# A change to a kernel

A Trainium2 kernel in Tile. Each change is traced through the code before it is run; then its result is given, and at the end why.

## The inputs

From the reference program:

~~~python
D_MODEL = 1024
BATCH = 1
SEQ = 1024
DEPTH = 1
HEAD_DIM = 64
GRID_W = 64
NA_HEADS = 8
NA_KH_MAX = 8
NA_KW = 16
NA_QCB = NA_KW
NA_SPAN = 2 * NA_KW
SW_HEADS = 8
SW_KV_HEADS = 2
SW_WINDOW = 128
SW_BLOCK = 128
T5_BUCKETS = 32
T5_MAX_DIST = 128
FFN_HIDDEN = -(-8 * D_MODEL // (3 * 256)) * 256
A_W = NA_HEADS * HEAD_DIM
B_QW = SW_HEADS * HEAD_DIM
B_KVW = SW_KV_HEADS * HEAD_DIM
IN_WIDTHS = [A_W, A_W, A_W, B_QW, B_KVW, B_KVW, D_MODEL, D_MODEL]
IN_WIDTH = sum(IN_WIDTHS)
IN_SPLITS = list(np.cumsum(IN_WIDTHS)[:-1])
RMS_EPS = 1e-6
NEG_INF = -1e30
kernel_name = "hybrid_natten_swa_gated_encoder_block"
_drawn_inputs = setup_inputs
def setup_inputs(seed: int = 0) -> dict:
    key = jax.random.key(seed)
    ks = jax.random.split(key, 18)
    f32 = jnp.float32
    def w(k, shape, fan_in):
        return jax.random.normal(k, shape, f32) * fan_in ** -0.5
    def gain(k, shape):
        return 1.0 + 0.05 * jax.random.normal(k, shape, f32)
    return {
        "x": jax.random.normal(ks[0], (BATCH, SEQ, D_MODEL), f32),
        "norm_mix": gain(ks[1], (DEPTH, D_MODEL)),
        "w_in": w(ks[2], (DEPTH, D_MODEL, IN_WIDTH), D_MODEL),
        "q_norm_a": gain(ks[3], (DEPTH, HEAD_DIM)),
        "k_norm_a": gain(ks[4], (DEPTH, HEAD_DIM)),
        "rpb_a": 0.1 * jax.random.normal(ks[5], (DEPTH, 2 * NA_KH_MAX - 1, 2 * NA_KW - 1, NA_HEADS), f32),
        "q_norm_b": gain(ks[6], (DEPTH, HEAD_DIM)),
        "k_norm_b": gain(ks[7], (DEPTH, HEAD_DIM)),
        "sink_b": 1.0 + 0.5 * jax.random.normal(ks[8], (DEPTH, SW_HEADS), f32),
        "t5_table": 0.1 * jax.random.normal(ks[9], (T5_BUCKETS, SW_HEADS), f32),
        "w_branch_a": w(ks[10], (DEPTH, A_W, D_MODEL), A_W),
        "w_branch_b": w(ks[11], (DEPTH, B_QW, D_MODEL), B_QW),
        "w_out": w(ks[12], (DEPTH, D_MODEL, D_MODEL), D_MODEL),
        "norm_ffn": gain(ks[13], (DEPTH, D_MODEL)),
        "w_gate": w(ks[14], (DEPTH, D_MODEL, FFN_HIDDEN), D_MODEL),
        "w_up": w(ks[15], (DEPTH, D_MODEL, FFN_HIDDEN), D_MODEL),
        "w_down": w(ks[16], (DEPTH, FFN_HIDDEN, D_MODEL), FFN_HIDDEN),
    }
def setup_inputs(seed=0):
    import zlib
    import numpy as np
    out = dict(_drawn_inputs(seed))
    spreads = {}
    factors = {'norm_mix': 5.489,
     'q_norm_a': 8.0,
     'k_norm_a': 8.0,
     'rpb_a': 6.878,
     'q_norm_b': 8.0,
     'k_norm_b': 8.0,
     'sink_b': 8.0,
     't5_table': 8.0,
     'norm_ffn': 6.508}
    for name, (base, spread) in spreads.items():
        noise = np.random.default_rng([zlib.crc32(name.encode()), seed]).standard_normal(out[name].shape)
        drawn = base * np.exp(spread * noise) if base else spread * noise
        out[name] = __import__('jax').numpy.asarray(drawn.astype(out[name].dtype))
    for name, factor in factors.items():
        out[name] = (out[name] * factor).astype(out[name].dtype)
    return out
~~~

## The kernel

This version passes the check below. Parts that the changes do not touch are left out, as marked.

~~~python
from contextlib import ExitStack
import numpy as np
import concourse.bass as bass
import concourse.tile as tile
from concourse import mybir
from concourse.masks import make_identity
from concourse._compat import with_exitstack
F32 = mybir.dt.float32
F32R = mybir.dt.float32r
AF = mybir.ActivationFunctionType
ALU = mybir.AluOpType
AX = mybir.AxisListType
T = 1024
D = 1024
FFN = 2816
HD = 64
NEG = -1e30
EPS = 1e-6
@with_exitstack
def block_kernel(ctx, tc, x, xt, small, w_in, rpb, t5, w_ba, w_bb, w_out, w_gate, w_up, w_down,
                 onehot, swmask, namask, out):
    nc = tc.nc
    P = 128
    cst = ctx.enter_context(tc.tile_pool(name="cst", bufs=1))
    big = ctx.enter_context(tc.tile_pool(name="big", bufs=1))
    wp = ctx.enter_context(tc.tile_pool(name="wp", bufs=1))
    psp = ctx.enter_context(tc.tile_pool(name="psp", bufs=1, space=bass.MemoryType.PSUM))
    drp = ctx.enter_context(tc.tile_pool(name="drp", bufs=1, space=bass.MemoryType.DRAM))
    ctx.enter_context(tc.manual_schedule(engines={mybir.EngineType.PE}))
    BANKS = {"pj": 3, "s": 2, "t": 2, "o": 1}
    RING = ("pj", "pj", "s", "s", "t", "t", "pj", "o")
    def bank(tag, name):
        return psp.tile([P, 512], F32, tag=tag, name=name, bufs=BANKS[tag])
    def f(ap):
        return ap.bitcast(F32)
    def split(hi, lo, src, eng=None, scale=None):
        if scale is None:
            nc.scalar.copy(hi, src)
            (eng or nc.vector).tensor_tensor(lo, src, f(hi), ALU.subtract)
        else:
            nc.scalar.activation(hi, src, AF.Copy, scale=scale)
            nc.vector.scalar_tensor_tensor(lo, src, scale, f(hi), op0=ALU.mult, op1=ALU.subtract)
    NWU = 8
    def w_hi(name):
        return wp.tile([P, 512], F32R, tag="whi", name=name + "h", bufs=NWU)
    def w_lo(name):
        return wp.tile([P, 512], F32R, tag="wlo", name=name + "l", bufs=NWU)
    def w_stage(name):
        return wp.tile([P, 1024], F32, tag="wst", name=name + "s", bufs=2)
    def slot_u(nm, dt=F32):
        return big.tile([P, T], dt, tag="U", name=nm, bufs=8)
    def slot_v(nm, dt=F32):
        return big.tile([P, T], dt, tag="V", name=nm, bufs=8)
    def operand(tag, nm):
        z = big.tile([P, 2, 512], F32R, tag=tag, name=nm, bufs=16 if tag == "H" else 8)
        return z[:, 0, :], z[:, 1, :]
    def half_cols(h):
        return slice(h * 512, h * 512 + 512)
    def tok(t):
        return slice(t * P, (t + 1) * P)
    ident = cst.tile([P, P], F32, name="ident")
    make_identity(nc, ident)
    mhalf = cst.tile([P, 8], F32, name="mhalf")
    nc.gpsimd.memset(mhalf, -0.5)
    cols = cst.tile([P, 28], F32, name="cols")
    gmix = cols[:, 0:8]
# ... lines 67 to 70 left out
    def rsqrt_mean(dst, ss, n, width):
        nc.gpsimd.tensor_scalar(dst, ss, 1.0 / n, EPS, op0=ALU.mult, op1=ALU.add)
        nc.gpsimd.tensor_tensor(dst, dst, mhalf[:, :width], ALU.pow)
    ones = cst.tile([P, P], F32, name="ones")
# ... lines 75 to 78 left out
    rows_rs = cst.tile([P, 8], F32, name="rows_rs")
    rows_eps = cst.tile([P, 8], F32, name="rows_eps")
    wide_rs = [cst.tile([P, 512], F32, name=f"wide_rs{c}") for c in range(2)]
    def load_x(c, j, kk=None):
        r = slice(256 * j, 256 * j + 256) if kk is None else tok(2 * j + kk)
        dst = xts[c][j] if kk is None else xts[c][j][:, kk:kk + 1, :]
        nc.sync.dma_start(dst, xt[r, half_cols(c)].rearrange("(k p) t -> p k t", p=P))
    def feature(k, c):
        split(*h[k][c], xts[c][k // 2][:, k % 2, :], scale=gmix[:, k:k + 1])
    rows = {}
    def load_rows(t):
        rows[t] = slot_u(f"rows{t}")
        nc.sync.dma_start(rows[t], x[tok(t), :])
    def row_norm(c):
        d = slice(4 * c, 4 * c + 4)
        for t in range(4 * c, 4 * c + 4):
            nc.scalar.activation(rows[t], rows[t], AF.Square, accum_out=rows_rs[:, t:t + 1])
        nc.gpsimd.tensor_scalar(rows_rs[:, d], rows_rs[:, d], 1.0 / D, EPS, op0=ALU.mult, op1=ALU.add)
        nc.gpsimd.tensor_scalar(rows_eps[:, d], rows_rs[:, d], EPS, 1.0, op0=ALU.mult, op1=ALU.mult)
        nc.gpsimd.tensor_tensor(rows_rs[:, d], rows_rs[:, d], mhalf[:, 0:4], ALU.pow)
    def wide_norm(c, ps):
        dg = slot_u(f"diag{c}")[:, :512]
        for j in range(4):
            nc.vector.tensor_scalar_mul(dg[:, tok(j)], ident, rows_rs[:, 4 * c + j:4 * c + j + 1])
        for j in range(4):
            nc.tensor.matmul(ps[:, tok(j)], ones, dg[:, tok(j)], start=True, stop=True)
        nc.scalar.copy(wide_rs[c], ps)
    def load_small():
        nc.scalar.dma_start(cols, small)
        nc.vector.tensor_scalar_mul(nsink, nsink, -1.0)
        for b in "ab":
            nc.vector.tensor_scalar_mul(gq[b], gq[b], HD ** -0.5)
    warm = cst.tile([P, 1], F32, name="warm")
# ... lines 112 to 114 left out
    o_dram = drp.tile([8 * P, T], F32, name="o_dram")
    swe = drp.tile([8, 512], F32, name="swe")
    nae = drp.tile([64, 744], F32, name="nae")
    g_dram = drp.tile([32 * P, 512], F32, name="g_dram")
    y_dram = drp.tile([9 * P, 512], F32, name="y_dram")
    x1_dram = drp.tile([D, T], F32, name="x1_dram")
    f_dram = drp.tile([18 * P, 512], F32, name="f_dram")
    u_dram = drp.tile([77 * P, 512], F32, name="u_dram")
    vnat = drp.tile([2 * T, HD], F32, name="vnat")
    order = [("na", 0), ("sw", 0), ("na", 1), ("sw", 1), ("na", 2), ("na", 3)]
    def group_columns(kind, idx):
        if kind == "na":
            return ((128 * idx, 128), (512 + 128 * idx, 128), (1024 + 128 * idx, 128)), 2, 2
        return ((1536 + 256 * idx, 256), (2048 + 64 * idx, 64), (2176 + 64 * idx, 64)), 4, 1
    class GroupWeights:
        def __init__(self, gi, spare=()):
            self.gi, self.spare = gi, spare
            self.ranges = group_columns(*order[gi])[0]
            self.st, self.his, self.los = [], [], []
        def load(self, u):
            st = (self.spare[u - 2] if self.spare and u > 1 else w_stage(f"wg{self.gi}_{u}"))[:, :768]
            st = st.rearrange("p (k c) -> p k c", k=2)
            c0 = 0
            for off, w in self.ranges:
                nc.sync.dma_start(st[:, :, c0:c0 + w],
                                  w_in[0, u * 256:(u + 1) * 256, off:off + w].rearrange("(k p) c -> p k c", p=P))
                c0 += w
            self.st.append(st)
        def split(self, k):
            hi, lo = w_hi(f"wg{self.gi}_{k}"), w_lo(f"wg{self.gi}_{k}")
            split(hi[:, :384], lo[:, :384], self.st[k // 2][:, k % 2, :], nc.gpsimd if k % 2 and self.gi > 1 else nc.vector)
            self.his.append(hi)
            self.los.append(lo)
        def all(self):
            for u in range(4):
                self.load(u)
                self.split(2 * u)
                self.split(2 * u + 1)
            return self
    groups = {}
    ready = set()
    att = {}
    def pop(pending):
        if pending:
            pending.pop(0)()
            if len(pending) == 1:
                pending.pop(0)()
    def projection(gi, weights, pending, after=None):
# ... lines 163 to 165 left out
        _, nq, nk = group_columns(kind, idx)
# ... lines 167 to 175 left out
        def layout(s0):
            sw = kind == "sw"
            def rev_put(z, own, oth, src, g):
                if sw:
                    def to(z, rows):
                        return z[rows, :].rearrange("p (b r h x) -> p b r h x", b=8, r=2, h=2)[:, :, :, 1 - s0 // 4, :]
                    src = src.rearrange("p (b r x) -> p b r x", b=8, r=2)[:, :, ::-1, ::-1]
                else:
                    def to(z, rows):
                        return z[rows, s0 * P:(s0 + 4) * P].rearrange("p (b x) -> p b x", b=4)
                    src = src.rearrange("p (b x) -> p b x", b=4)[:, :, ::-1]
                nc.scalar.activation(to(z, own), src, AF.Copy, scale=g)
                nc.vector.scalar_tensor_tensor(to(z, oth), src, g, f(to(z, own)), op0=ALU.mult, op1=ALU.subtract)
            def spot(tp, rows, j):
                return tp[rows, :].rearrange("p (r s c) -> p s r c", s=4, r=16)[:, j] if sw else tp[rows, tok(j)]
            def rows16(z):
                return z.rearrange("p (r x) -> p r x", r=16) if sw else z
            def put(z, rows):
                if not sw:
                    return z[rows, s0 * P:(s0 + 4) * P]
                return z[rows, :].rearrange("p (r h x) -> p r h x", r=16, h=2)[:, :, s0 // 4, :]
            def put_both(z, own, oth, src, g):
                nc.scalar.activation(put(z, own), rows16(src), AF.Copy, scale=g)
                nc.vector.scalar_tensor_tensor(put(z, oth), rows16(src), g, f(put(z, own)),
                                               op0=ALU.mult, op1=ALU.subtract)
            def pair(p_):
                tq = bank("pj", f"tq{gi}_{s0}_{p_}")
                for j in range(4):
                    nc.tensor.transpose(spot(tq, slice(0, P), j), qns[s0 + j][:, tok(p_)], ident)
                for e in range(2):
                    own, oth = slice(e * HD, e * HD + HD), slice(HD - e * HD, 2 * HD - e * HD)
                    rev_put(q[2 * p_ + e], own, oth, tq[own, :], gq[b][own, :])
            def keys():
                tk = bank("pj" if gi else "o", f"tk{gi}_{s0}")
                for j in range(4):
                    nc.tensor.transpose(spot(tk, slice(0, nk * HD), j), qns[s0 + j][:, nq * HD:nqk], ident)
                for e in range(nk):
                    own, oth = slice(e * HD, e * HD + HD), slice(HD - e * HD, 2 * HD - e * HD)
                    put_both(k1[e], own, oth, tk[own, :], gk[b][own, :])
                    for c in ([slice(0, T)] if s0 and kind == "sw" else
                              [slice(s0 * P, s0 * P + 512)] if kind == "na" else []):
                        nc.sync.dma_start(f(k2[e][oth, c]), f(k1[e][own, c]))
                        nc.sync.dma_start(f(k2[e][own, c]), f(k1[e][oth, c]))
            def done():
                if s0 == 4:
                    if late_v:
                        split(v[0][:, :, 0, :], v[0][:, :, 1, :], late_v.pop())
                    ready.add(gi)
            return [keys] + [lambda p_=p_: pair(p_) for p_ in range(nq // 2)] + [done]
        def multiply(ps, t, k):
            lh, ll = (z[:, tok(t % 4)] for z in h[k][t // 4])
            nc.tensor.matmul(ps[:, :384], lh, his[k][:, :384], start=(k == 0), stop=False)
            nc.tensor.matmul(ps[:, :384], lh, los[k][:, :384], start=False, stop=False)
            nc.tensor.matmul(ps[:, :384], ll, his[k][:, :384], start=False, stop=(k == 7))
        def finish(tiles):
            norms = {}
            for t, ps in tiles:
                ss = norms[t] = ap.tile([P, 8], F32, tag="ss", name=f"ss{gi}_{t}", bufs=4)
                qn = ap.tile([P, 320], F32, tag="qn", name=f"qn{gi}_{t}", bufs=5)
# ... lines 235 to 241 left out
            for t, ps in tiles:
# ... lines 243 to 249 left out
                else:
                    vs = ap.tile([P, HD], F32, tag="vs", name=f"vs{gi}_{t}", bufs=2)
# ... lines 252 to 284 left out
        for t in range(8):
            ps = bank("pj", f"pj{gi}_{t}")
            for k in range(8):
# ... lines 288 to 292 left out
                if after and t == 7 and k:
                    after.split(k - 1)
                    if k in (2, 4):
                        after.load(k // 2 + 1)
                if gi == 1 and t in (2, 3) and k == 7:
                    wide_norm(t - 2, bank("pj", f"wide{t}"))
                yield 0.489
            pending += finish([(t, ps)])
            if after and t == 7:
                after.split(7)
    def load_units(nm, src, n):
        st = w_stage(nm).rearrange("p (k c) -> p k c", c=P)
        nc.sync.dma_start(st[:, :n, :], src.rearrange("(k p) c -> p k c", p=P))
        blocks = []
        for u in range(n // 4):
            hi, lo = w_hi(f"{nm}_{u}"), w_lo(f"{nm}_{u}")
            split(hi, lo, st[:, 4 * u:4 * u + 4, :].rearrange("p k c -> p (k c)"))
            blocks += [(hi[:, tok(kk)], lo[:, tok(kk)]) for kk in range(4)]
        return blocks
    def product(ps, blocks, moving):
        n = len(blocks)
        for k, ((wh, wl), (mh, ml)) in enumerate(zip(blocks, moving)):
            nc.tensor.matmul(ps, wh, mh, start=(k == 0), stop=False)
            nc.tensor.matmul(ps, wh, ml, start=False, stop=False)
            nc.tensor.matmul(ps, wl, mh, start=False, stop=(k == n - 1))
            yield 0.648
    def run(gen):
        for _ in gen:
            pass
    def gate_weights(br, d):
        off = (2304, 3328)[br] + d * P
        return load_units(f"wg{br}{d}", w_in[0, :, off:off + P], 8)
    def gate_rows(d, br, half):
        row = (4 * d + 2 * br + half) * P
        return g_dram[row:row + P, :]
    def plain_gate(d, br, wg, step=None):
        for half in range(2):
            pg = bank("pj", f"pg{d}_{br}_{half}")
            for k, cost in enumerate(product(pg, wg, [h[k][half] for k in range(8)])):
                if step:
                    step(half, k)
                yield cost
            raw = wp.tile([P, 512], F32, tag=("whi", "wlo")[half], name=f"graw{d}_{br}_{half}", bufs=NWU)
            nc.vector.tensor_mul(raw, pg, wide_rs[half])
            nc.sync.dma_start(gate_rows(d, br, half), raw)
    def filler(pending):
        for gi in range(1, len(order)):
            for i, cost in enumerate(projection(gi, weights[gi], pending, weights.get(gi + 1))):
                if gi == len(order) - 1 and i == 58:
                    wg = gate_weights(1, 0)
                yield cost
        todo = [(0, 1), (1, 1), (0, 0), (1, 0)]
        for i, (d, br) in enumerate(todo[:3]):
            def step(half, k):
                if (half, k) == (0, 7):
                    step.next = gate_weights(*todo[i + 1][::-1])
                if (half, k) in ((0, 6), (1, 3), (2, 1)):
                    pop(pending)
            yield from plain_gate(d, br, wg, step)
            wg = step.next
        last_gate.append(wg)
    last_gate = []
    pending = []
    spare = {0: [slot_u("wst2"), slot_u("wst3")], 1: [slot_v("wst4"), slot_v("wst5")]}
    weights = {gi: GroupWeights(gi, spare.get(gi, ())) for gi in range(len(order))}
    idle = bank("o", "idle")
    for i in range(26):
        nc.tensor.transpose(idle[:, tok(i % 4)], ident, ident)
    with tc.tile_pool(name="at", bufs=1) as ap:
        att["pool"] = ap
        def window_table():
            oh = ap.tile([P, 512], F32, tag="bias", name="oh", bufs=2)
            swm = ap.tile([P, 512], F32, tag="bias", name="swm", bufs=2)
            t5s = ap.tile([P, 8], F32, name="t5s")
            nc.scalar.dma_start(oh[:32, :], onehot)
            nc.scalar.dma_start(swm[:8, :], swmask)
            nc.scalar.dma_start(t5s[:32, :], t5)
            yield
            pe = bank("t", "pswe")
            nc.tensor.matmul(pe[:8, :], t5s[:32, :8], oh[:32, :], start=True, stop=True)
            nc.vector.tensor_add(swm[:8, :], pe[:8, :], swm[:8, :])
            nc.sync.dma_start(swe, swm[:8, :])
        def load_tables():
            for h in range(8):
                src = rpb[h:h + 1, :, :]
                nc.sync.dma_start(nae[8 * h:8 * h + 8, :].rearrange("p (a b) -> p a b", b=24),
                                  bass.AP(src.tensor, src.offset, [[1, 8], [31, 31], [1, 24]]))
        def load_bias(hd):
            kind, h = hd["kind"], hd["h"]
            bt = hd["table"] = ap.tile([P, 768], F32, tag="bias", name=f"b{kind}{h}", bufs=2)
            if kind == "sw":
                src = swe[h:h + 1, 0:384]
                nc.sync.dma_start(bt[:, :384], bass.AP(src.tensor, src.offset, [[1, P], [1, 384]]))
                return
            hd["raw"] = ap.tile([P, 384], F32, tag="braw", name=f"br{kind}{h}", bufs=1)
            src = nae[8 * h:8 * h + 1, 0:384]
            nc.sync.dma_start(hd["raw"], bass.AP(src.tensor, src.offset, [[24, 16], [744, 8], [1, 384]]))
            nc.sync.dma_start(bt, namask)
        def bias_table(hd):
            bt = hd["table"]
            if hd["kind"] == "sw":
                return lambda qb: bt[:, 128:384] if qb == 0 else (bt[:, 0:256] if qb == 7 else bt[:, 0:384])
            v = hd["raw"].rearrange("p (a d b) -> p d a b", a=16, d=3)
            for o in (0, 384):
                ins = nc.vector.tensor_add(
                    bt[:, o:o + 384].rearrange("p (d a b) -> p d a b", d=3, a=16), v,
                    bt[:, o:o + 384].rearrange("p (d a b) -> p d a b", d=3, a=16))
                if hd is not heads[0]:
                    tc.keep_in_program_order(ins)
            return lambda qb: bt[:, 512:768] if qb == 0 else (bt[:, 384:640] if qb == 7 else bt[:, 0:384])
# ... lines 403 to 408 left out
        def scores(hd, qb):
# ... lines 410 to 418 left out
            E = ap.tile([P, 388], F32, tag="E", name="E" + nm_, bufs=5)
            nm = ap.tile([P, 2], F32, tag="nm", name="nm" + nm_, bufs=5)
# ... lines 421 to 432 left out
        def flip(hd, kb):
# ... lines 434 to 440 left out
            ph = ap.tile([P, 384], F32R, tag="ph", name="ph" + nm_, bufs=4)
            pl = ap.tile([P, 384], F32R, tag="pl", name="pl" + nm_, bufs=4)
# ... lines 443 to 445 left out
        def store_half(hd, half):
            gi, e = hd["gi"], hd["hl"] % 2
            pair = (gi, hd["hl"] // 2)
            if pair not in of_tiles:
                of_tiles[pair] = ap.tile([P, T], F32, tag="of", name=f"of{gi}_{hd['hl']}", bufs=1)
            of = of_tiles[pair]
            own, oth = slice(e * HD, e * HD + HD), slice(HD - e * HD, 2 * HD - e * HD)
            O = hd["O"][half]
# ... lines 454 to 483 left out
        def fill(target):
            done_chunks[0] = max(done_chunks[0], target)
            while done_chunks[1] < done_chunks[0]:
                if next(fill_it, None) is None:
                    done_chunks[1] = 1 << 30
                done_chunks[1] += 1
# ... lines 490 to 492 left out
        LT, LP = 3, 5
# ... lines 494 to 521 left out
        for i, _ in enumerate(projection(0, weights[0], pending, weights[1])):
            if i == 31:
                run(table)
        plan = []
        due = [64 * gi + (26 if gi == 0 else 18 if order[gi][0] == "sw" else 12) for gi in range(len(order))]
        n_fill = 64 * (len(order) - 1) + 48
        due.append(n_fill)
        for gi, (kind, _) in enumerate(order):
            m = 8 * group_columns(*order[gi])[1]
            lo, hi = due[gi], due[gi + 1]
            span = m - 2 if gi < len(order) - 1 else m + LP
            plan += [lo + (hi - lo) * min(1.0, (i + 1) / span) for i in range(m)]
        plan += [plan[-1] + (n_fill - plan[-1]) * (i + 1) / LP for i in range(LP)]
        for g in range(n + LP):
            before = plan[g - 1] if g else due[0]
            if g < n:
                hd, qb = steps[g]
                while hd["gi"] not in ready:
                    fill(done_chunks[1] + 1)
                if g == 0:
                    hd["bias"] = bias_table(hd)
                    opening.close()
                scores(hd, qb)
                if qb == 1 and g + 8 < n:
                    load_bias(steps[g + 8][0])
                if qb == 6 and g + 2 < n:
                    steps[g + 2][0]["bias"] = bias_table(steps[g + 2][0])
            fill((before + plan[g]) / 2)
            if 0 <= g - LP < n:
                values(*blocks[g - LP])
            fill(before + (plan[g] - before) * 0.75)
            if 0 <= g - LT < n:
                flip(*blocks[g - LT])
            fill(plan[g])
        fill(1e9)
    ORDER = (1, 5, 6, 2, 7, 3, 4)
    FIRST = (1, 2, 5, 6, 7, 3, 4)
    LAST2 = (1, 5, 6, 7, 3, 2, 4)
    hp = ctx.enter_context(tc.tile_pool(name="hp", bufs=1, reuse_waits="tile"))
    LO, HI = half_cols(0), half_cols(1)
    def scratch(nm):
        return hp.tile([P, 512], F32, tag="S", name=nm, bufs=2)
    def weight_sum(nm):
        return hp.tile([P, 512], F32, tag="ws", name=nm, bufs=6)
    def scratch2(nm):
        return hp.tile([P, 1024], F32, tag="e4", name=nm, bufs=6)
    def w_stage2(nm):
        return hp.tile([P, 1024], F32, tag="wf", name=nm, bufs=2)
    def halves(z):
        return z[:, LO], z[:, HI]
    def two(z, n=4):
        z = z[:, :2 * n * P].rearrange("p (j a c) -> p a j c", a=2, c=P)
        return [z[:, 0], z[:, 1]]
    def in_turn(*gens):
        gens = list(gens)
        while gens:
            gens = [g for g in gens if next(g, gens) is not gens]
    def bank_sets():
        return [{b: bank(RING[4 * i + n], f"bank{b}{i}") for n, b in enumerate("XYVZ")} for i in range(2)]
    class Seven:
        turn = 0
        def __init__(self, nm, a, n, mv, sets):
            self.nm, self.n, self.mv = nm, n, mv
            self.banks = sets[Seven.turn % 2]
            Seven.turn += 1
            (a11, a12), (a21, a22) = a
            s = [None] + [weight_sum(f"s{i}{nm}")[:, :n * P].rearrange("p (j c) -> p j c", c=P) for i in range(1, 5)]
            self.sums = [(s[1], a21, a22, ALU.add), (s[2], a11, s[1], ALU.subtract), (s[3], a21, a11, ALU.subtract),
                         (s[4], a12, s[2], ALU.add)]
            self.src = {1: a11, 2: a12, 3: s[4], 4: a22, 5: s[1], 6: s[2], 7: s[3]}
            self.parts = {}
        def add_up(self):
            while self.sums:
                nc.vector.tensor_tensor(*self.sums.pop(0))
        def prepare(self, p):
            if p not in self.parts:
                if p not in (1, 2, 4):
                    self.add_up()
                hi, lo = self.parts[p] = w_hi(f"{self.nm}_{p}"), w_lo(f"{self.nm}_{p}")
                split(*(z[:, :self.n * P].rearrange("p (j c) -> p j c", c=P) for z in (hi, lo)), self.src[p])
            return self.parts[p]
        def step(self, p):
            hi, lo = self.prepare(p)
            if "clean" not in self.banks:
                self.banks["clean"] = True
                bh = self.mv[p][0][0]
                for b in "YZ":
                    nc.tensor.matmul(self.banks[b], bh[:, :P], bh, start=True, stop=True)
            z = {1: "X", 2: "X", 5: "V", 6: "Y", 3: "Y"}.get(p, "Z")
            ps = self.banks[z]
            for j in range(self.n):
                bh, bl = self.mv[p][j]
                first, end = j == 0 and p in (1, 5), j == self.n - 1
                nc.tensor.matmul(ps, hi[:, tok(j)], bh, start=first, stop=False, skip_group_check=True)
                nc.tensor.matmul(ps, hi[:, tok(j)], bl, start=False, stop=False, skip_group_check=True)
                nc.tensor.matmul(ps, lo[:, tok(j)], bh, start=False, stop=end, skip_group_check=True)
            if p in (1, 6):
                nc.scalar.copy(self.banks["Y" if p == 1 else "Z"], ps)
    class TokenSums(dict):
        def __init__(self, nm, b11, b12, b22, ga=None, gb=None):
            t1, self.t2 = halves(scratch2(f"ta{nm}"))
            t3, self.t4 = halves(scratch2(f"tb{nm}"))
            self.gb, t2 = gb, self.t2
            self.update({1: (b11, ga), 5: (t1, ga), 6: (t2, None), 7: (t3, None)})
            nc.vector.tensor_tensor(t1, b12, b11, ALU.subtract)
            if ga is None:
                self[3] = (b22, None)
                nc.vector.tensor_tensor(t2, t1, b22, ALU.subtract)
                nc.vector.tensor_tensor(t3, b12, b22, ALU.subtract)
            else:
                g22 = scratch(f"g22{nm}")
                self[3] = (g22, None)
                nc.scalar.activation(g22, b22, AF.Copy, scale=gb)
                nc.vector.scalar_tensor_tensor(t2, t1, ga, g22, op0=ALU.mult, op1=ALU.subtract)
                nc.vector.scalar_tensor_tensor(t3, b12, ga, g22, op0=ALU.mult, op1=ALU.subtract)
        def rest(self, b21):
            self.update({2: (b21, self.gb), 4: (self.t4, None)})
            if self.gb is None:
                nc.vector.tensor_tensor(self.t4, b21, self.t2, ALU.add)
            else:
                nc.vector.scalar_tensor_tensor(self.t4, b21, self.gb, self.t2, op0=ALU.mult, op1=ALU.add)
            return self
    def dma(dst, src):
        tc.keep_in_program_order(nc.sync.dma_start(dst, src))
    mv = {1: [h[2 * j][0] for j in range(4)], 2: [h[2 * j + 1][0] for j in range(4)],
          3: [h[2 * j + 1][1] for j in range(4)]}
    for p, tag in ((5, "U"), (6, "U"), (7, "V"), (4, "V")):
        mv[p] = [operand(tag, f"hs{p}_{j}") for j in range(4)]
    def gate_loads(d):
        st = [w_stage(f"ga{d}"), w_stage2(f"gb{d}")]
        for br in range(2):
            off = (2304, 3328)[br] + d * P
            dma(st[br].rearrange("p (k c) -> p k c", c=P),
                w_in[0, :, off:off + P].rearrange("(k p) c -> p k c", p=P))
        return Seven(f"g{d}", [two(z) for z in st], 4, mv, sets)
    def gate_pair(d, order, then={}):
        s = pairs[d]
        ga, gb, p5 = scratch2(f"go{d}_0"), scratch2(f"go{d}_1"), scratch2(f"gp{d}")
        x, y, v, z = (s.banks[b] for b in "XYVZ")
        def out(br, half, dst, src):
            nc.vector.tensor_mul(dst, src, wide_rs[half])
            dma(gate_rows(d, br, half), dst)
        for p in order:
            s.step(p)
            if p == 2:
                out(0, 0, ga[:, LO], x)
            elif p == 5:
                nc.scalar.copy(p5[:, LO], v)
            elif p == 7:
                nc.vector.tensor_add(p5[:, HI], z, p5[:, LO])
                out(1, 1, gb[:, HI], p5[:, HI])
            elif p == 3:
                nc.vector.tensor_add(ga[:, HI], y, p5[:, LO])
                out(0, 1, ga[:, HI], ga[:, HI])
            elif p == 4:
                out(1, 0, gb[:, LO], z)
            then.get(p, lambda: None)()
            yield
    sets = bank_sets()
    pairs = {d: gate_loads(d) for d in (2, 3)}
    xs = {}
    def load_pair(j):
        xs[j] = scratch2(f"xe{j}"), scratch2(f"xo{j}")
        for a, z in enumerate(xs[j]):
            dma(z, xt[tok(2 * j + a), :])
    load_pair(0)
    for p in (1, 2):
        for d in (2, 3):
            pairs[d].prepare(p)
    for j in range(4):
        (b11, b12), (b21, b22) = (halves(z) for z in xs[j])
        t = TokenSums(f"h{j}", b11, b12, b22, gmix[:, 2 * j:2 * j + 1], gmix[:, 2 * j + 1:2 * j + 2]).rest(b21)
        if j < 3:
            load_pair(j + 1)
        for p in (5, 6, 7, 4):
            split(*mv[p][j], t[p][0], scale=t[p][1])
    run(plain_gate(1, 0, last_gate[0]))
    o_rows = {}
    def load_o(r0, half):
        for r in range(r0, r0 + 4):
            o_rows[r, half] = hi, lo = operand("H", f"o{r}_{half}")
            dma(f(lo), o_dram[tok(r), half_cols(half)])
            split(hi, lo, f(lo))
    wb, sgs = {}, {}
    def load_branch(d):
        st = w_stage(f"wb{d}")
        for br in (1, 0):
            dma(st[:, half_cols(br)].rearrange("p (k c) -> p k c", c=P),
                (w_ba, w_bb)[br][0, :, tok(d)].rearrange("(k p) c -> p k c", p=P))
        for br in (1, 0):
            hi, lo = w_hi(f"wb{br}{d}"), w_lo(f"wb{br}{d}")
            split(hi, lo, st[:, half_cols(br)])
            wb[d, br] = [(hi[:, tok(k)], lo[:, tok(k)]) for k in range(4)]
    def load_sg(d, half):
        z = sgs[d, half] = w_stage2(f"sg{d}_{half}")
        for br in (1, 0):
            dma(z[:, half_cols(br)], gate_rows(d, br, half))
    def prefetch(d):
        pairs[d] = gate_loads(d)
    in_turn(gate_pair(2, FIRST, {5: lambda: prefetch(4)}), gate_pair(3, FIRST))
    for d in range(4, 7):
        run(gate_pair(d, ORDER, {5: lambda: prefetch(d + 1)} | ({6: lambda: load_o(4, 0)} if d == 6 else {})))
    def behind_two():
        load_o(0, 0)
        load_o(4, 1)
    run(gate_pair(7, (1, 5, 6, 2, 3, 7, 4),
                  {5: lambda: load_branch(0), 6: lambda: load_sg(0, 0), 2: behind_two, 3: lambda: load_o(0, 1),
                   7: lambda: load_branch(1)}))
    sets = bank_sets()
    my = {}
    for p, tag in ((1, "U"), (5, "U"), (6, "V"), (2, "V")):
        my[p] = [None] * 4
    def out_loads(i):
        st = [w_stage(f"wo{i}_0"), w_stage2(f"wo{i}_1")]
        for a in range(2):
            dma(st[a].rearrange("p (k c) -> p k c", c=P),
                w_out[0, :, tok(2 * i + a)].rearrange("(k p) c -> p k c", p=P))
        return Seven(f"o{i}", [two(z) for z in st], 4, my, sets)
    turns = [(2 * j + e, half) for j in range(4) for half in range(2) for e in range(2)]
    y = {}
    for n, (d, half) in enumerate(turns):
        j, c = d // 2, half_cols(half)
        if half == 0:
            y[d] = scratch2(f"y{d}")
        if n + 1 < len(turns):
            load_sg(*turns[n + 1])
        both = sgs[d, half]
        nc.scalar.activation(both, both, AF.Sigmoid)
        for br in (1, 0):
            pb = bank(RING[(2 * n + 1 - br) % 8], f"pb{d}_{br}_{half}")
            sg = both[:, half_cols(br)]
            run(product(pb, wb[d, br], [o_rows[4 * br + r, half] for r in range(4)]))
            if br:
                nc.vector.tensor_mul(y[d][:, c], pb, sg)
# ... lines 756 to 758 left out
        if half == 0:
# ... lines 760 to 762 left out
            if j < 3:
                load_branch(d + 2)
            elif d == 7:
                my[7], my[3] = ([operand("H", f"y{p}_{i}") for i in range(4)] for p in (7, 3))
                for m, q in enumerate((7, 3)):
                    for i in range(3):
                        hi, lo = my[q][i]
                        row = (3 * m + i) * P
                        dma(f(lo), y_dram[row:row + P, :])
                        split(hi, lo, f(lo))
        elif d % 2:
            (b11, b12), (b21, b22) = halves(y[d - 1]), halves(y[d])
            t = TokenSums(f"y{j}", b11, b12, b22).rest(b21)
            for p in (5, 6):
                my[p][j] = operand("U" if p == 5 else "V", f"y{p}_{j}")
                split(*my[p][j], t[p][0])
            for m, p in enumerate((7, 3, 4)):
                row = (3 * m + j) * P
                if j < 3:
                    dma(y_dram[row:row + P, :], t[p][0])
        if n == len(turns) - 2:
            loads = out_loads(0)
    my[4] = [operand("H", f"y4_{j}") for j in range(4)]
    for q in (7, 3, 4):
        for i in range(4) if q == 4 else (3,):
            hi, lo = my[q][i]
            if i < 3:
                row = (6 + i) * P
                dma(f(lo), y_dram[row:row + P, :])
            split(hi, lo, f(lo) if i < 3 else t[q][0])
    NF = FFN // P
    hid = {}
    def prefetch_ffn(i):
        st = [w_stage(f"wg{i}_"), w_stage2(f"wu{i}_")]
        for t, w in zip(st, (w_gate, w_up)):
            dma(t.rearrange("p (k c) -> p k c", c=P), w[0, :, tok(i)].rearrange("(k p) c -> p k c", p=P))
        hid[i] = Seven(f"f{i}", [two(z) for z in st], 4, mx, sets)
    mx = {1: [operand("H", f"f1_{j}") for j in range(4)]}
    r = {}
    def out_row(i, a):
        r[i, a] = scratch2(f"r{i}_{a}")
        dma(r[i, a], xt[tok(2 * i + a), :])
    for a in range(2):
        out_row(0, a)
    both_sums = scratch2("sums")
    raw_t = {}
    pairs = {0: loads}
    BACK = (5, 6, 7, 3, 2, 4)
    def feed(n, j):
        hi, lo = mx[BACK[n]][j]
        src, scale = raw_t[j][BACK[n]]
        if j < 3:
            row = (3 * n + j) * P
            dma(f(lo), f_dram[row:row + P, :])
            src = f(lo)
        split(hi, lo, src, scale=scale)
    def out_pair(i, order, then={}):
        s = pairs[i]
        ra = r[i, 0], r[i, 1]
        x, y, v, z = (s.banks[b] for b in "XYVZ")
        ga, gb = (gffn[:, 2 * i + a:2 * i + a + 1] for a in range(2))
        def done(a, half, bank_):
            c = half_cols(half)
            nc.vector.tensor_add(ra[a][:, c], bank_, ra[a][:, c])
            dma(x1_dram[tok(2 * i + a), c], ra[a][:, c])
        def squares(a, half):
            c = half_cols(half)
            if i or (a, half) not in ((0, 0), (1, 1)):
                sq = scratch(f"sq{i}_{a}_{half}")
                nc.scalar.activation(sq, ra[a][:, c], AF.Square)
                nc.vector.tensor_add(both_sums[:, c], both_sums[:, c], sq)
            else:
                nc.scalar.activation(both_sums[:, c], ra[a][:, c], AF.Square)
# ... lines 836 to 865 left out
    def prefetch_out(i):
        pairs[i] = out_loads(i)
    def first_feeds():
        for n in range(4):
            mx[BACK[n]] = [operand("UUVV"[n], f"f{BACK[n]}_{j}") for j in range(4)]
            for j in range(3):
                feed(n, j)
    for i in range(3):
        out_pair(i, ORDER if i else FIRST, {6: lambda: prefetch_out(i + 1)})
    out_pair(3, ORDER, {6: lambda: prefetch_ffn(0), 2: lambda: (first_feeds(), prefetch_ffn(1))})
    mv = mx
    for n in (4, 5):
        mx[BACK[n]] = [operand("H", f"f{BACK[n]}_{j}") for j in range(4)]
# ... lines 879 to 881 left out
    def ffn_norm(half, ss):
        for j in range(4):
            nc.tensor.matmul(ss[:, j:j + 1], both_sums[:, tok(4 * half + j)], ones[:, 0:1], start=True, stop=True)
        rs = hp.tile([P, 4], F32, tag="rs", name=f"rs{half}", bufs=2)
        nc.vector.tensor_scalar(rs, ss[:, 0:4], 1.0 / D, EPS, op0=ALU.mult, op1=ALU.add)
        nc.gpsimd.tensor_tensor(rs, rs, mhalf[:, 0:4], ALU.pow)
        dg = scratch(f"dg{half}")
        for j in range(4):
            nc.vector.tensor_scalar_mul(dg[:, tok(j)], ident, rs[:, j:j + 1])
        return dg
    def spread_norm(half, dg, rb):
        for j in range(4):
            nc.tensor.matmul(rb[:, tok(j)], ones, dg[:, tok(j)], start=True, stop=True)
        nc.scalar.copy(rsb[half], rb)
    def gated(dst, src, half):
        nc.vector.tensor_mul(dst, src, rsb[half])
        nc.scalar.activation(dst, dst, AF.Silu)
        nc.vector.tensor_mul(dst, dst, rsb[half])
    us = {}
    def hidden(i, order=ORDER, ahead=1):
        s = hid[i]
        sg_lo, sg_hi = halves(scratch2(f"sg{i}"))
        p5, c22 = halves(scratch2(f"p5{i}"))
        y, z, v = (s.banks[b] for b in "YZV")
        for p in order:
            s.step(p)
            if p == 2:
                gated(sg_lo, s.banks["X"], 0)
            elif p == 5:
                nc.scalar.copy(p5, v)
            elif p == 7:
                nc.vector.tensor_add(c22, z, p5)
            elif p == 3:
                nc.vector.tensor_add(sg_hi, y, p5)
                gated(sg_hi, sg_hi, 1)
            elif p == 4:
                u = us[i] = big.tile([P, T], F32, tag="H", name=f"uT{i}", bufs=16)
                nc.vector.tensor_mul(u[:, LO], z, sg_lo)
                nc.vector.tensor_mul(u[:, HI], c22, sg_hi)
                if i % 2:
                    keep(i // 2, us[i - 1], u)
            if p == order[2] and 1 < i + ahead < NF and i + ahead not in hid:
                prefetch_ffn(i + ahead)
            yield p
    def keep(k, u0, u1):
        (b11, b12), (b21, b22) = halves(u0), halves(u1)
        t = TokenSums(f"u{k}", b11, b12, b22).rest(b21)
        for n, p in enumerate(ORDER):
            row = (7 * k + n) * P
            nc.sync.dma_start(u_dram[row:row + P, :], t[p][0])
    ga, gb = (hidden(i, LAST2) for i in range(2))
    for g in (ga, gb, ga, gb, ga, gb):
        next(g)
    dg = [ffn_norm(half, sets[half]["V"]) for half in range(2)]
    next(ga)
    next(gb)
    for half in range(2):
        spread_norm(half, dg[half], sets[half]["V"])
    in_turn(ga, gb)
    for i in range(2, NF - 2):
        run(hidden(i))
    prefetch_ffn(NF - 1)
    in_turn(*(hidden(i) for i in (NF - 2, NF - 1)))
    acc = [big.tile([P, T], F32, tag="H", name=f"acc{m}", bufs=16) if m < 4 else scratch2(f"acc{m}")
           for m in range(8)]
    for m in range(8):
        dma(acc[m], x1_dram[tok(m), :])
    for ch, (k0, n) in enumerate(((0, 4), (4, 4), (8, 3))):
        for q, p in enumerate(ORDER):
            for j in range(n):
                hi, lo = mv[p][j]
                row = (7 * (k0 + j) + q) * P
                nc.sync.dma_start(f(lo), u_dram[row:row + P, :])
                split(hi, lo, f(lo))
        def down(i):
            st = w_stage(f"wda{ch}{i}"), w_stage2(f"wdb{ch}{i}")
            src = w_down[0, 2 * k0 * P:2 * (k0 + n) * P, 2 * i * P:2 * (i + 1) * P]
            src = src.rearrange("(j a p) c -> a p j c", a=2, p=P)
            for a in range(2):
                nc.sync.dma_start(st[a][:, :256 * n].rearrange("p (j c) -> p j c", c=256), src[a])
            ks = [t[:, :256 * n].rearrange("p (j c) -> p j c", c=256) for t in st]
            s = Seven(f"d{ch}{i}", [[z[:, :, tok(r)] for z in ks] for r in range(2)], n, mv, sets)
            for p in ORDER:
                s.step(p)
                for z, m, h in {2: ("X00",), 5: ("V01", "V11"), 7: ("Z11",), 3: ("Y01",), 4: ("Z10",)}.get(p, ()):
                    m, c = 2 * i + int(m), half_cols(int(h))
                    nc.vector.tensor_add(acc[m][:, c], s.banks[z], acc[m][:, c])
                    if ch == 2 and p != 5:
                        nc.sync.dma_start(out[tok(m), c], acc[m][:, c])
                yield
        for i in (0, 2):
            in_turn(down(i), down(i + 1))
def _shape_constants():
    i = np.arange(511)
# ... lines 976 to 987 left out
    tiles = []
# ... lines 989 to 994 left out
    return onehot, swmask, np.ascontiguousarray(np.concatenate(tiles, axis=1)[::-1])
_INS = ["x", "xt", "small", "w_in", "rpb_a", "t5_table", "w_branch_a", "w_branch_b", "w_out",
        "w_gate", "w_up", "w_down"]
def _small(inputs):
    parts = [np.asarray(inputs["norm_mix"])[0].reshape(8, 128).T]
    for name in ("q_norm_a", "k_norm_a", "q_norm_b", "k_norm_b"):
        parts.append(np.tile(np.asarray(inputs[name])[0], 2)[:, None])
    parts.append(np.broadcast_to(np.asarray(inputs["sink_b"]), (128, 8)))
    parts.append(np.asarray(inputs["norm_ffn"])[0].reshape(8, 128).T)
    return np.concatenate(parts, axis=1)
def kernel(**inputs):
# ... lines 1006 to 1009 left out
    def add(name, a):
        a = np.ascontiguousarray(a)
        arrays[f"in_{name}_dram"] = a
        args.append(nc.dram_tensor(f"in_{name}_dram", a.shape, mybir.dt.from_np(a.dtype), kind="ExternalInput").ap())
# ... lines 1014 to 1026 left out
    args.append(nc.dram_tensor("out_0_dram", (D, T), F32, kind="ExternalOutput").ap())
# ... lines 1028 to 1033 left out
~~~

## The check

Each version is built for the chip and then run in the instruction-level simulator with its race detector on. The run must end, and the outputs must be finite and agree with the reference within bounds. A version can fail by a data race, a semaphore race, a deadlock, NaN or inf, wrong values, a read of memory that it has not written, or a refusal by the build. The simulator fills memory that was never written with NaN and refuses most reads of bytes that still belong to an earlier tile. Tile gives a tile its slot at its first write; tiles of one tag take their slots in the order in which the code first writes them, while other ready work may be reordered; a deadlock over slots is found when the kernel is built.

## Change 1, to the kernel above

~~~diff
--- before.py
+++ after.py
@@ -325,14 +325,15 @@
     def gate_rows(d, br, half):
         row = (4 * d + 2 * br + half) * P
         return g_dram[row:row + P, :]
-    def plain_gate(d, br, wg, step=None):
+    def plain_gate(d, br, wg, step=None, room=None):
         for half in range(2):
             pg = bank("pj", f"pg{d}_{br}_{half}")
             for k, cost in enumerate(product(pg, wg, [h[k][half] for k in range(8)])):
                 if step:
                     step(half, k)
                 yield cost
-            raw = wp.tile([P, 512], F32, tag=("whi", "wlo")[half], name=f"graw{d}_{br}_{half}", bufs=NWU)
+            nm = f"graw{d}_{br}_{half}"
+            raw = room(nm) if room else wp.tile([P, 512], F32, tag=("whi", "wlo")[half], name=nm, bufs=NWU)
             nc.vector.tensor_mul(raw, pg, wide_rs[half])
             nc.sync.dma_start(gate_rows(d, br, half), raw)
     def filler(pending):
@@ -556,6 +557,7 @@
         fill(1e9)
     ORDER = (1, 5, 6, 2, 7, 3, 4)
     FIRST = (1, 2, 5, 6, 7, 3, 4)
+    EARLY = (1, 2, 3, 5, 6, 7, 4)
     LAST2 = (1, 5, 6, 7, 3, 2, 4)
     hp = ctx.enter_context(tc.tile_pool(name="hp", bufs=1, reuse_waits="tile"))
     LO, HI = half_cols(0), half_cols(1)
@@ -580,23 +582,23 @@
         return [{b: bank(RING[4 * i + n], f"bank{b}{i}") for n, b in enumerate("XYVZ")} for i in range(2)]
     class Seven:
         turn = 0
-        def __init__(self, nm, a, n, mv, sets):
-            self.nm, self.n, self.mv = nm, n, mv
+        def __init__(self, nm, a, n, mv, sets, early=False):
+            self.nm, self.n, self.mv, self.early = nm, n, mv, early
             self.banks = sets[Seven.turn % 2]
             Seven.turn += 1
             (a11, a12), (a21, a22) = a
             s = [None] + [weight_sum(f"s{i}{nm}")[:, :n * P].rearrange("p (j c) -> p j c", c=P) for i in range(1, 5)]
-            self.sums = [(s[1], a21, a22, ALU.add), (s[2], a11, s[1], ALU.subtract), (s[3], a21, a11, ALU.subtract),
-                         (s[4], a12, s[2], ALU.add)]
+            self.sums = {1: (s[1], a21, a22, ALU.add), 2: (s[2], a11, s[1], ALU.subtract),
+                         3: (s[3], a21, a11, ALU.subtract), 4: (s[4], a12, s[2], ALU.add)}
             self.src = {1: a11, 2: a12, 3: s[4], 4: a22, 5: s[1], 6: s[2], 7: s[3]}
             self.parts = {}
-        def add_up(self):
-            while self.sums:
-                nc.vector.tensor_tensor(*self.sums.pop(0))
+        def add_up(self, *which):
+            for i in which:
+                if i in self.sums:
+                    nc.vector.tensor_tensor(*self.sums.pop(i))
         def prepare(self, p):
             if p not in self.parts:
-                if p not in (1, 2, 4):
-                    self.add_up()
+                self.add_up(*{5: (1,), 6: (1, 2), 7: (3,), 3: (1, 2, 4)}.get(p, ()))
                 hi, lo = self.parts[p] = w_hi(f"{self.nm}_{p}"), w_lo(f"{self.nm}_{p}")
                 split(*(z[:, :self.n * P].rearrange("p (j c) -> p j c", c=P) for z in (hi, lo)), self.src[p])
             return self.parts[p]
@@ -607,16 +609,16 @@
                 bh = self.mv[p][0][0]
                 for b in "YZ":
                     nc.tensor.matmul(self.banks[b], bh[:, :P], bh, start=True, stop=True)
-            z = {1: "X", 2: "X", 5: "V", 6: "Y", 3: "Y"}.get(p, "Z")
+            z = {1: "X", 2: "X", 5: "V", 6: "Z" if self.early else "Y", 3: "Y"}.get(p, "Z")
             ps = self.banks[z]
             for j in range(self.n):
                 bh, bl = self.mv[p][j]
-                first, end = j == 0 and p in (1, 5), j == self.n - 1
+                first, end = j == 0 and (p in (1, 5) or self.early and p == 3), j == self.n - 1
                 nc.tensor.matmul(ps, hi[:, tok(j)], bh, start=first, stop=False, skip_group_check=True)
                 nc.tensor.matmul(ps, hi[:, tok(j)], bl, start=False, stop=False, skip_group_check=True)
                 nc.tensor.matmul(ps, lo[:, tok(j)], bh, start=False, stop=end, skip_group_check=True)
-            if p in (1, 6):
-                nc.scalar.copy(self.banks["Y" if p == 1 else "Z"], ps)
+            if p == 1 or p == 6 and not self.early:
+                nc.scalar.copy(self.banks["Z" if self.early or p == 6 else "Y"], ps)
     class TokenSums(dict):
         def __init__(self, nm, b11, b12, b22, ga=None, gb=None):
             t1, self.t2 = halves(scratch2(f"ta{nm}"))
@@ -651,9 +653,9 @@
         st = [w_stage(f"ga{d}"), w_stage2(f"gb{d}")]
         for br in range(2):
             off = (2304, 3328)[br] + d * P
-            dma(st[br].rearrange("p (k c) -> p k c", c=P),
+            (nc.sync.dma_start if d < 4 else dma)(st[br].rearrange("p (k c) -> p k c", c=P),
                 w_in[0, :, off:off + P].rearrange("(k p) c -> p k c", p=P))
-        return Seven(f"g{d}", [two(z) for z in st], 4, mv, sets)
+        return Seven(f"g{d}", [two(z) for z in st], 4, mv, sets, early=d < 4)
     def gate_pair(d, order, then={}):
         s = pairs[d]
         ga, gb, p5 = scratch2(f"go{d}_0"), scratch2(f"go{d}_1"), scratch2(f"gp{d}")
@@ -667,10 +669,14 @@
                 out(0, 0, ga[:, LO], x)
             elif p == 5:
                 nc.scalar.copy(p5[:, LO], v)
+            elif p == 6 and s.early:
+                nc.vector.tensor_add(ga[:, HI], z, p5[:, LO])
+                nc.vector.tensor_add(ga[:, HI], y, ga[:, HI])
+                out(0, 1, ga[:, HI], ga[:, HI])
             elif p == 7:
                 nc.vector.tensor_add(p5[:, HI], z, p5[:, LO])
                 out(1, 1, gb[:, HI], p5[:, HI])
-            elif p == 3:
+            elif p == 3 and not s.early:
                 nc.vector.tensor_add(ga[:, HI], y, p5[:, LO])
                 out(0, 1, ga[:, HI], ga[:, HI])
             elif p == 4:
@@ -678,24 +684,46 @@
             then.get(p, lambda: None)()
             yield
     sets = bank_sets()
-    pairs = {d: gate_loads(d) for d in (2, 3)}
     xs = {}
-    def load_pair(j):
+    def load_pair(j, put=dma):
         xs[j] = scratch2(f"xe{j}"), scratch2(f"xo{j}")
         for a, z in enumerate(xs[j]):
-            dma(z, xt[tok(2 * j + a), :])
-    load_pair(0)
-    for p in (1, 2):
+            put(z, xt[tok(2 * j + a), :])
+    def row_sums(j):
+        (b11, b12), (b21, b22) = (halves(z) for z in xs[j])
+        ga, gb = (gmix[:, 2 * j + a:2 * j + a + 1] for a in range(2))
+        (h5, l5), (h6, l6), (h7, l7), (h4, l4) = (mv[p][j] for p in (5, 6, 7, 4))
+        t1, t2 = halves(scratch2(f"ta{j}"))
+        t3, t4 = halves(scratch2(f"tb{j}"))
+        g22 = scratch(f"g22h{j}")
+        nc.scalar.activation(g22, b22, AF.Copy, scale=gb)
+        nc.vector.tensor_tensor(t1, b12, b11, ALU.subtract)
+        nc.scalar.activation(h5, t1, AF.Copy, scale=ga)
+        nc.vector.scalar_tensor_tensor(t2, t1, ga, g22, op0=ALU.mult, op1=ALU.subtract)
+        nc.scalar.copy(h6, t2)
+        nc.vector.scalar_tensor_tensor(l5, t1, ga, f(h5), op0=ALU.mult, op1=ALU.subtract)
+        nc.vector.scalar_tensor_tensor(t3, b12, ga, g22, op0=ALU.mult, op1=ALU.subtract)
+        nc.scalar.copy(h7, t3)
+        nc.vector.scalar_tensor_tensor(t4, b21, gb, t2, op0=ALU.mult, op1=ALU.add)
+        last = nc.scalar.copy(h4, t4)
+        if j < 2:
+            with tc.issue_after(last.ins):
+                load_pair(j + 2, nc.scalar.dma_start)
+        for t, hi, lo in ((t2, h6, l6), (t3, h7, l7), (t4, h4, l4)):
+            nc.vector.tensor_tensor(lo, t, f(hi), ALU.subtract)
+    load_pair(0, nc.sync.dma_start)
+    load_pair(1, nc.sync.dma_start)
+    pairs = {d: gate_loads(d) for d in (2, 3)}
+    row_sums(0)
+    for d in (2, 3):
+        pairs[d].prepare(1)
+    row_sums(1)
+    for p in (2, 3):
         for d in (2, 3):
             pairs[d].prepare(p)
-    for j in range(4):
-        (b11, b12), (b21, b22) = (halves(z) for z in xs[j])
-        t = TokenSums(f"h{j}", b11, b12, b22, gmix[:, 2 * j:2 * j + 1], gmix[:, 2 * j + 1:2 * j + 2]).rest(b21)
-        if j < 3:
-            load_pair(j + 1)
-        for p in (5, 6, 7, 4):
-            split(*mv[p][j], t[p][0], scale=t[p][1])
-    run(plain_gate(1, 0, last_gate[0]))
+    row_sums(2)
+    row_sums(3)
+    run(plain_gate(1, 0, last_gate[0], room=scratch))
     o_rows = {}
     def load_o(r0, half):
         for r in range(r0, r0 + 4):
@@ -718,12 +746,14 @@
             dma(z[:, half_cols(br)], gate_rows(d, br, half))
     def prefetch(d):
         pairs[d] = gate_loads(d)
-    in_turn(gate_pair(2, FIRST, {5: lambda: prefetch(4)}), gate_pair(3, FIRST))
+    in_turn(gate_pair(2, EARLY, {6: lambda: prefetch(4)}), gate_pair(3, EARLY))
     for d in range(4, 7):
         run(gate_pair(d, ORDER, {5: lambda: prefetch(d + 1)} | ({6: lambda: load_o(4, 0)} if d == 6 else {})))
     def behind_two():
         load_o(0, 0)
         load_o(4, 1)
+    for p in ORDER:
+        pairs[7].prepare(p)
     run(gate_pair(7, (1, 5, 6, 2, 3, 7, 4),
                   {5: lambda: load_branch(0), 6: lambda: load_sg(0, 0), 2: behind_two, 3: lambda: load_o(0, 1),
                    7: lambda: load_branch(1)}))
@@ -795,7 +825,8 @@
     def prefetch_ffn(i):
         st = [w_stage(f"wg{i}_"), w_stage2(f"wu{i}_")]
         for t, w in zip(st, (w_gate, w_up)):
-            dma(t.rearrange("p (k c) -> p k c", c=P), w[0, :, tok(i)].rearrange("(k p) c -> p k c", p=P))
+            (dma if i < 2 else nc.sync.dma_start)(t.rearrange("p (k c) -> p k c", c=P),
+                                                  w[0, :, tok(i)].rearrange("(k p) c -> p k c", p=P))
         hid[i] = Seven(f"f{i}", [two(z) for z in st], 4, mx, sets)
     mx = {1: [operand("H", f"f1_{j}") for j in range(4)]}
     r = {}
@@ -898,7 +929,7 @@
         nc.scalar.activation(dst, dst, AF.Silu)
         nc.vector.tensor_mul(dst, dst, rsb[half])
     us = {}
-    def hidden(i, order=ORDER, ahead=1):
+    def hidden(i, order=ORDER):
         s = hid[i]
         sg_lo, sg_hi = halves(scratch2(f"sg{i}"))
         p5, c22 = halves(scratch2(f"p5{i}"))
@@ -920,8 +951,10 @@
                 nc.vector.tensor_mul(u[:, HI], c22, sg_hi)
                 if i % 2:
                     keep(i // 2, us[i - 1], u)
-            if p == order[2] and 1 < i + ahead < NF and i + ahead not in hid:
-                prefetch_ffn(i + ahead)
+            if 0 < i < NF - 2 and p == order[2]:
+                prefetch_ffn(i + 1)
+            elif i == NF - 3 and p == order[5]:
+                prefetch_ffn(i + 2)
             yield p
     def keep(k, u0, u1):
         (b11, b12), (b21, b22) = halves(u0), halves(u1)
@@ -940,7 +973,6 @@
     in_turn(ga, gb)
     for i in range(2, NF - 2):
         run(hidden(i))
-    prefetch_ffn(NF - 1)
     in_turn(*(hidden(i) for i in (NF - 2, NF - 1)))
     acc = [big.tile([P, T], F32, tag="H", name=f"acc{m}", bufs=16) if m < 4 else scratch2(f"acc{m}")
            for m in range(8)]
~~~

### Trace

1. Hunks in order.
 - `plain_gate` takes `room`; the raw tile may leave tags `whi`/`wlo`.
 - New order `EARLY`.
 - `Seven`: `early` flag; `sums` becomes a dict and each product draws only its own sums (tag `ws`); banks Y and Z change roles when early.
 - `gate_loads`: plain DMA and `early` for d 2, 3.
 - `gate_pair`: an early branch at p 6, and p 3 gives no early output.
 - `row_sums` replaces `TokenSums` for h, with loads two ahead on the ScalarE queue (tags `e4`, `S`, `U`, `V`); prepares 1, 2, 3 come before; `room=scratch`.
 - Pair 2's prefetch(4) moves to p 6; pair 7 is prepared ahead.
 - `prefetch_ffn` is a plain DMA from i = 2; `hidden` issues tile 21's prefetch itself.

2. Do the early products still give the four blocks? In the old form X = p1+p2, Y = p1+p6+p3, Z = p1+p6+p7(+p4), with p5 added from SBUF. Early: `nc.scalar.copy(self.banks["Z" if self.early or p == 6 else "Y"], ps)` puts p1 in Z; p6 goes to `"Z" if self.early`; p3 goes alone to Y. At p 6 the output is z + p5, then + y, so p1+p6+p5+p3, the old c12. At p 7, Z+p5 is p1+p6+p7+p5. At p 4, Z is p1+p6+p7+p4. All agree. p5[:, LO] is written at p 5, which `EARLY = (1, 2, 3, 5, 6, 7, 4)` puts before 6. The copy of X at p 1 is emitted before p2 adds to X, so X still holds p1 alone.

3. Written bits. The Trainium skill's PSUM page says a matmul without first_mm adds where the bit is set, and that ScalarE writes leave bits alone. The clean matmuls write all 512 columns of Y and Z with start=True, so Z's bits are set; the copy seeds p1; p6 has `first` False and adds. p3 has `first` True at j = 0: only its first matmul (hi by bh) clears and overwrites Y, and the other eleven add. Pair 4 reuses sets[0] without a new clean: Y's bits stay set from p3, Z's from p6, p7 and p4, so the old seeding by copy works. X and V start themselves at p 1 and p 5.

4. Operand rules. `tensor_add(ga[:, HI], z, p5[:, LO])` and `tensor_add(ga[:, HI], y, ga[:, HI])` have one PSUM input each, on VectorE, all at partition 0. The second is in place with identical patterns. Legal.

5. Do the per-product sums cover their inputs? 5 needs s1; 6 needs s2, which reads s1, and (1, 2) gives both; 7 needs s3; 3 needs s4 = a12 + s2 and gets (1, 2, 4). `pop(i)` after `if i in self.sums` avoids a repeat. Every order runs an input before its reader. A left-out caller of `add_up()` without arguments would now do nothing; out_pair is partly left out, but `prepare` itself asks for what each product needs.

6. `ws`, 6 slots. Pairs 2 and 3: prepare(3) writes s1, s2, s4 of each, six tiles. s3 of pair 2 is seventh, at prepare(7); s4 of pair 2 was freed by its p 3 split, and s1 by the p 5 split. Interleaved hidden or down pairs: s1, s1, s2, s2, s3, s3, then s4 takes s1's slot, free after p 5 and s2. No wait on anything later.

7. `whi`/`wlo`, 8 slots. last_gate holds 2, prepares 1, 2, 3 of two pairs hold 6: eight. The earlier graw frees when its store ends. `room=scratch` keeps the new raw tiles out. p 5 of pair 2 is the ninth, waiting on plain_gate(1, 0)'s matmuls, which precede it on TensorE. Even if a p 3 split had to wait on those matmuls, they need only h, wg and pj banks, not ScalarE's later work. Pair 7's seven prepares wait on pair 6's matmuls, which are earlier; load_branch(0) after step 5 takes the eighth slot and p 1's. Closed.

8. `S`, 2 slots: g22h0 to g22h3, graw, graw. Each g22h is last read by the t3 op, and each raw by its store. No hold across a later write.

9. `e4`, 6 slots: xe0, xo0, xe1, xo1, ta0, tb0. xe2 and xo2 need xe0, xo0: read by t1, t3, g22 and t4, all emitted before `last`, which itself reads t4. `tc.issue_after(last.ins)` puts the loads behind it on ScalarE, where the wait is already satisfied. ta1, tb1 reuse ta0, tb0 after l6, l7, l4 are written. Trip 1 loads pair 3; trips 2 and 3 load nothing (`j < 2`). Then go2, gp2 and their pair 3 fellows: six tiles, none needing a later store. ScalarE may issue DMAs, fp32 to fp32.

10. Values in `row_sums`: hi5 = ga·t1 and l5 its remainder; t2 = ga·t1 - g22; t3 = ga·b12 - g22; t4 = gb·b21 + t2. These match the removed `TokenSums` branch and its split scales. Every hi is copied before `f(hi)` is read. First writes on U (5, 6) and V (7, 4) keep the old order.

11. Can later sums make the staging slots deadlock? ga4 at p 6 of pair 2 now waits on s3 of pair 2 (prepare 7), and gb4 on the p 4 split, both emitted later. The SP queue then holds the stores behind it. Do prepares 7 and 4 need those stores? They need `ws` and `whi` slots, the latter freed by matmuls that wait on splits and on ScalarE or VectorE reads of PSUM, not on those stores; go2_1's slot was free. No cycle. `prefetch_ffn(1)` at p 2 of out_pair 3 waits likewise on s3, s4 and p 4, again weights only.

12. `hidden`: i = 1..19 prefetch 2..20 at order[2]; i = 19 at order[5] = 3 also prefetches 21, replacing the removed call. hid[20] and hid[21] exist before use, and `Seven.turn` keeps its sequence. wu21 waits on the p 4 split of 19, emitted next and independent of SP; keep(9)'s stores only follow. At i = 1, wg2 and wu2 wait on hidden(0)'s later splits; these need TensorE steps fed by loads already emitted.

13. DRAM: the plain DMAs still pass through Tile's dependencies; they only lose a forced order, and g_dram rows and their readers are unchanged.

14. No fault follows. The riskiest access is ga4's load over ga2 while s3 is still unread; it closes because `prepare(7)` depends on no store behind it. The next is Y's restart, closed by `self.early and p == 3`. What remains is the builder's scheduling of unkept DMAs and the unseen part of out_pair. The forecast is a pass.

Verdict before the run: it passes the check (chance of passing: 82 in 100).

### Result

The version passed the check.

## Why change 1 passed

A near version deadlocked:

~~~text
DeadlockException: Deadlock detected!
Tile s4g3_5569 (needed by I-5629, InstTensorTensor from kernel.py::597) is waiting for a slot of tag 'ws' of pool 'hp' (bufs=6); all of that tag's slots are held by s1g2_5554, s1g3_5566, s2g2_5555, s2g3_5567, s3g2_5556, s3g3_5568.
If the tiles on a line above must be live at the same time, raise bufs= for their tag or give some of them another tag.
  line 1058, in kernel: with tile.TileContext(nc, schedule_with_timeline_sim=True) as tc:
~~~

From that version to this one (the hunks that bear on the fault; one other is left out):

~~~diff
--- before.py
+++ after.py
@@ -589,15 +589,15 @@
             (a11, a12), (a21, a22) = a
             s = [None] + [weight_sum(f"s{i}{nm}")[:, :n * P].rearrange("p (j c) -> p j c", c=P) for i in range(1, 5)]
-            self.sums = [(s[1], a21, a22, ALU.add), (s[2], a11, s[1], ALU.subtract), (s[3], a21, a11, ALU.subtract),
-                         (s[4], a12, s[2], ALU.add)]
+            self.sums = {1: (s[1], a21, a22, ALU.add), 2: (s[2], a11, s[1], ALU.subtract),
+                         3: (s[3], a21, a11, ALU.subtract), 4: (s[4], a12, s[2], ALU.add)}
             self.src = {1: a11, 2: a12, 3: s[4], 4: a22, 5: s[1], 6: s[2], 7: s[3]}
             self.parts = {}
-        def add_up(self):
-            while self.sums:
-                nc.vector.tensor_tensor(*self.sums.pop(0))
+        def add_up(self, *which):
+            for i in which:
+                if i in self.sums:
+                    nc.vector.tensor_tensor(*self.sums.pop(i))
         def prepare(self, p):
             if p not in self.parts:
-                if p not in (1, 2, 4):
-                    self.add_up()
+                self.add_up(*{5: (1,), 6: (1, 2), 7: (3,), 3: (1, 2, 4)}.get(p, ()))
                 hi, lo = self.parts[p] = w_hi(f"{self.nm}_{p}"), w_lo(f"{self.nm}_{p}")
                 split(*(z[:, :self.n * P].rearrange("p (j c) -> p j c", c=P) for z in (hi, lo)), self.src[p])
~~~

The tight place is tag `ws`: six slots, and `prepare(3)` now runs for pairs 2 and 3 before any product. Product 3 reads s[4] = a12 + s[2], and s[2] = a11 - s[1], so three sums per pair are enough. `3: (1, 2, 4)` in `add_up` draws just those: s1, s2, s4 of two pairs, six tiles for six slots. s3 comes only with `7: (3,)`, and by then `prepare(5)` has split s1 of both pairs, which frees slots.

The near version's `add_up` ran `while self.sums:` and drew all four sums at the first product outside 1, 2, 4. Pair g2 took s1, s2, s3, s4 in order, and g3 asked for the same four: eight tiles, seven of them still needed once s4g2 is released. The message fits: s1, s2, s3 of g2 and of g3 hold all six slots and `s4g3` waits. s4g2 is not among the holders: tiles of one tag are first written in code order, so it was written before the s1g3 that now holds a slot, and it had been released after its split for product 3. The s1, s2 and s3 tiles are released by their splits for 5, 6 and 7, which first write `whi` and `wlo` tiles after those of g3's product 3 in code order. Tiles of one tag are first written in that order, and g3's split for product 3 itself waits for s4g3, so no slot can come free. The message supplies the slot rule; the code supplies the count. One hunk of the repair is not printed, but the message names only `ws`, and the printed hunk changes what is drawn from it.

On a chip. No chip run of this version is shown, and a pass in the simulator leaves that open.

The trace in hindsight. The forecast was right. Step 6 decided it: "six tiles" for s1, s2, s4 of two pairs against bufs=6, with s3 seventh; the recount agrees. Step 5 gives the dependence of product 3 on 1, 2, 4 correctly.

Step 7 is right: "load_branch(0) after step 5 takes the eighth slot and p 1's" holds, since seven prepares leave one slot of eight and it needs two.

Step 9: "last ... itself reads t4" is correct, and the new loads stand behind the reads of xe and xo.

Step 11 found no cycle in the staging order, and step 14 left the unkept DMAs and the unseen part of `out_pair` in doubt; the pass settles these for the build and simulator. Step 5's caveat on a left-out `add_up()` caller is settled likewise.

To carry over. When a product is moved earlier for two interleaved sets, count the tiles of its helper tag that must be live at the same time; draw only the sums that product needs if the tag has no spare slots.
